# RoPE for mixer C: even/odd-split head layout with an on-chip partition swap by DMA, and the host-side weight, norm and table layout that goes with it

A Trainium2 kernel in Tile, reviewed for correctness before it was run.

## The reference

~~~python
import math
import jax, jax.numpy as jnp
from jax import lax
import numpy as np
D_MODEL = 2048
BATCH = 1
SEQ = 512
DEPTH = 2
HEAD_DIM = 64
N_MIXERS = 4
MIX_WIDTH = D_MODEL
GROUP_WIDTH = MIX_WIDTH // N_MIXERS
GROUP_HEADS = GROUP_WIDTH // HEAD_DIM
A_KV_HEADS = 2
A_RADIUS = 128
C_KV_HEADS = 2
C_BLOCK = 128
ROPE_THETA = 10000.0
NA_ROWS = 8
NA_COLS = 16
D_CONFIGS = ((128, 1), (512, 4), (2048, 16))
GRID_W = 64
T5_BUCKETS = 32
T5_MAX_DIST = 1024
T5_HEADS = 2 * GROUP_HEADS
EPS = 1e-6
NEG = -1e30
KV_A = A_KV_HEADS * HEAD_DIM
KV_C = C_KV_HEADS * HEAD_DIM
SPLITS = (GROUP_WIDTH, KV_A, KV_A, GROUP_WIDTH,
          GROUP_WIDTH, GROUP_WIDTH, GROUP_WIDTH, GROUP_WIDTH,
          GROUP_WIDTH, KV_C, KV_C, GROUP_WIDTH,
          GROUP_WIDTH, GROUP_WIDTH, GROUP_WIDTH, GROUP_WIDTH)
IN_WIDTH = sum(SPLITS)
kernel_name = "hybrid_parallel_heads_bidir_encoder"
def rms_norm(x, w):
    xf = x.astype(jnp.float32)
    y = xf * lax.rsqrt(jnp.mean(xf * xf, axis=-1, keepdims=True) + EPS)
    return (y * w.astype(jnp.float32)).astype(x.dtype)
def t5_bucket(rel):
    half = T5_BUCKETS // 2
    exact = half // 2
    n = jnp.abs(rel)
    big = exact + (jnp.log(jnp.maximum(n, exact).astype(jnp.float32) / exact)
                   / math.log(T5_MAX_DIST / exact) * (half - exact)).astype(jnp.int32)
    big = jnp.minimum(big, half - 1)
    return jnp.where(rel > 0, half, 0) + jnp.where(n < exact, n, big)
def t5_window_bias(table, head_lo, blk, step):
    i = jnp.arange(blk)[:, None]
    c = jnp.arange(3 * blk)[None, :]
    rel = (c - blk - i) * step
    b = table.astype(jnp.float32)[t5_bucket(rel)][..., head_lo:head_lo + GROUP_HEADS]
    return jnp.transpose(b, (2, 0, 1))
def neighbour_blocks(x, blk):
    pad = [(0, 0), (blk, blk)] + [(0, 0)] * (x.ndim - 2)
    xp = jnp.pad(x, pad)
    nb = x.shape[1] // blk
    xb = xp.reshape(x.shape[0], nb + 2, blk, *x.shape[2:])
    return jnp.concatenate([xb[:, :-2], xb[:, 1:-1], xb[:, 2:]], axis=2)
def window_attention_stats(q, k, v, radius, bias):
    B, L, Hkv, G, dh = q.shape
    blk = radius
    Lp = -(-L // blk) * blk
    nb = Lp // blk
    qb = jnp.pad(q, [(0, 0), (0, Lp - L)] + [(0, 0)] * 3).reshape(B, nb, blk, Hkv, G, dh)
    padk = [(0, 0), (0, Lp - L)] + [(0, 0)] * 2
    kb = neighbour_blocks(jnp.pad(k, padk), blk)
    vb = neighbour_blocks(jnp.pad(v, padk), blk)
    s = jnp.einsum('bnqhgd,bnchd->bnhgqc', qb, kb).astype(jnp.float32) * dh ** -0.5 + bias
    qpos = jnp.arange(nb)[:, None, None] * blk + jnp.arange(blk)[None, :, None]
    kpos = jnp.arange(nb)[:, None, None] * blk + jnp.arange(3 * blk)[None, None, :] - blk
    valid = (jnp.abs(kpos - qpos) <= radius) & (kpos >= 0) & (kpos < L)
    s = jnp.where(valid[None, :, None, None], s, NEG)
    m = jnp.max(s, axis=-1)
    p = jnp.exp(s - m[..., None])
    l = jnp.sum(p, axis=-1)
    o = jnp.einsum('bnhgqc,bnchd->bnqhgd', p.astype(v.dtype), vb).astype(jnp.float32)
    o = o.reshape(B, Lp, Hkv, G, dh)[:, :L]
    m = jnp.transpose(m, (0, 1, 4, 2, 3)).reshape(B, Lp, Hkv, G)[:, :L]
    l = jnp.transpose(l, (0, 1, 4, 2, 3)).reshape(B, Lp, Hkv, G)[:, :L]
    return m, l, o
def mixer_window_sink(q, k, v, sink, bias):
    B, L = q.shape[:2]
    G = GROUP_HEADS // A_KV_HEADS
    qh = q.reshape(B, L, A_KV_HEADS, G, HEAD_DIM)
    kh = k.reshape(B, L, A_KV_HEADS, HEAD_DIM)
    vh = v.reshape(B, L, A_KV_HEADS, HEAD_DIM)
    m, l, o = window_attention_stats(qh, kh, vh, A_RADIUS, bias)
    sk = sink.astype(jnp.float32).reshape(A_KV_HEADS, G)
    m2 = jnp.maximum(m, sk)
    a = jnp.exp(m - m2)
    den = l * a + jnp.exp(sk - m2)
    out = o * (a / den)[..., None]
    return out.reshape(B, L, GROUP_WIDTH).astype(q.dtype)
def mixer_neighbourhood(q, k, v, rpb):
    B, L = q.shape[:2]
    H = GROUP_HEADS
    rows = L // GRID_W
    kr = min(NA_ROWS, rows)
    qg = q.reshape(B, rows, GRID_W, H, HEAD_DIM)
    kg = k.reshape(B, rows, GRID_W, H, HEAD_DIM)
    vg = v.reshape(B, rows, GRID_W, H, HEAD_DIM)
    cols = jnp.arange(GRID_W)
    col_start = jnp.clip(cols - NA_COLS // 2, 0, GRID_W - NA_COLS)
    col_idx = col_start[:, None] + jnp.arange(NA_COLS)[None, :]
    dc = col_idx - cols[:, None] + (NA_COLS - 1)
    rpb = rpb.astype(jnp.float32)
    def one_row(args):
        q_row, r = args
        start = jnp.clip(r - kr // 2, 0, rows - kr)
        kband = lax.dynamic_slice_in_dim(kg, start, kr, axis=1)[:, :, col_idx]
        vband = lax.dynamic_slice_in_dim(vg, start, kr, axis=1)[:, :, col_idx]
        dr = start + jnp.arange(kr) - r + (NA_ROWS - 1)
        bias = rpb[:, dr[None, :, None], dc[:, None, :]]
        s = jnp.einsum('bwhd,brwjhd->bhwrj', q_row, kband).astype(jnp.float32) * HEAD_DIM ** -0.5
        p = jax.nn.softmax(s + bias[None], axis=(-2, -1))
        return jnp.einsum('bhwrj,brwjhd->bwhd', p.astype(v.dtype), vband)
    out = lax.map(one_row, (jnp.moveaxis(qg, 1, 0), jnp.arange(rows)))
    return jnp.moveaxis(out, 0, 1).reshape(B, L, GROUP_WIDTH)
def axial_rope_tables(L):
    t = jnp.arange(L)
    row = (t // GRID_W).astype(jnp.float32)
    col = (t % GRID_W).astype(jnp.float32)
    axis_dim = HEAD_DIM // 2
    inv = ROPE_THETA ** (-jnp.arange(0, axis_dim, 2, dtype=jnp.float32) / axis_dim)
    ang = jnp.concatenate([row[:, None] * inv[None], col[:, None] * inv[None]], axis=-1)
    return jnp.cos(ang), jnp.sin(ang)
def apply_rope(x, cos, sin):
    xf = x.astype(jnp.float32).reshape(*x.shape[:-1], HEAD_DIM // 2, 2)
    x0, x1 = xf[..., 0], xf[..., 1]
    c = cos[None, :, None]
    s = sin[None, :, None]
    out = jnp.stack([x0 * c - x1 * s, x0 * s + x1 * c], axis=-1)
    return out.reshape(x.shape).astype(x.dtype)
def mixer_axial_dense(q, k, v, q_scale, k_scale, cos, sin):
    B, L = q.shape[:2]
    G = GROUP_HEADS // C_KV_HEADS
    qh = rms_norm(q.reshape(B, L, GROUP_HEADS, HEAD_DIM), q_scale)
    kh = rms_norm(k.reshape(B, L, C_KV_HEADS, HEAD_DIM), k_scale)
    qh = apply_rope(qh, cos, sin).reshape(B, L, C_KV_HEADS, G, HEAD_DIM)
    kh = apply_rope(kh, cos, sin)
    vh = v.reshape(B, L, C_KV_HEADS, HEAD_DIM)
    nb = L // C_BLOCK
    qb = jnp.moveaxis(qh.reshape(B, nb, C_BLOCK, C_KV_HEADS, G, HEAD_DIM), 1, 0)
    def one_block(qblk):
        s = jnp.einsum('bqhgd,bkhd->bhgqk', qblk, kh).astype(jnp.float32) * HEAD_DIM ** -0.5
        p = jax.nn.softmax(s, axis=-1)
        return jnp.einsum('bhgqk,bkhd->bqhgd', p.astype(vh.dtype), vh)
    out = lax.map(one_block, qb)
    return jnp.moveaxis(out, 0, 1).reshape(B, L, GROUP_WIDTH)
def mixer_dilated(q, k, v, biases):
    B, L = q.shape[:2]
    H = GROUP_HEADS
    ms, ls, os_ = [], [], []
    for (window, dil), bias in zip(D_CONFIGS, biases):
        radius = window // 2 // dil
        def to_sub(t):
            return (t.reshape(B, L // dil, dil, H, HEAD_DIM).transpose(0, 2, 1, 3, 4)
                    .reshape(B * dil, L // dil, H, HEAD_DIM))
        def from_sub(t):
            return t.reshape(B, dil, L // dil, *t.shape[2:]).swapaxes(1, 2).reshape(B, L, *t.shape[2:])
        m, l, o = window_attention_stats(to_sub(q)[:, :, :, None], to_sub(k), to_sub(v), radius, bias)
        ms.append(from_sub(m))
        ls.append(from_sub(l))
        os_.append(from_sub(o))
    mmax = jnp.maximum(jnp.maximum(ms[0], ms[1]), ms[2])
    scales = [jnp.exp(m - mmax) for m in ms]
    num = os_[0] * scales[0][..., None] + os_[1] * scales[1][..., None] + os_[2] * scales[2][..., None]
    den = ls[0] * scales[0] + ls[1] * scales[1] + ls[2] * scales[2]
    return (num / den[..., None]).reshape(B, L, GROUP_WIDTH).astype(q.dtype)
def setup_inputs(seed: int = 0) -> dict:
    key = jax.random.key(seed)
    ks = jax.random.split(key, 13)
    D = D_MODEL
    nrm = jax.random.normal
    f32 = jnp.float32
    return {
        "x": nrm(ks[0], (BATCH, SEQ, D), f32),
        "c": nrm(ks[1], (BATCH, D), f32),
        "w_ada": nrm(ks[2], (DEPTH, D, 3 * D), f32) * (0.5 * D ** -0.5),
        "b_ada": 0.02 * nrm(ks[3], (DEPTH, 3 * D), f32),
        "norm_w": 1.0 + 0.02 * nrm(ks[4], (DEPTH, D), f32),
        "w_in": nrm(ks[5], (DEPTH, D, IN_WIDTH), f32) * D ** -0.5,
        "w_out": nrm(ks[6], (DEPTH, MIX_WIDTH, D), f32) * MIX_WIDTH ** -0.5,
        "attn_sink": nrm(ks[7], (DEPTH, GROUP_HEADS), f32),
        "na_rpb": 0.1 * nrm(ks[8], (DEPTH, GROUP_HEADS, 2 * NA_ROWS - 1, 2 * NA_COLS - 1), f32),
        "q_norm_w": 1.0 + 0.02 * nrm(ks[9], (DEPTH, HEAD_DIM), f32),
        "k_norm_w": 1.0 + 0.02 * nrm(ks[10], (DEPTH, HEAD_DIM), f32),
        "t5_table": 0.1 * nrm(ks[11], (T5_BUCKETS, T5_HEADS), f32),
        "final_norm_w": 1.0 + 0.02 * nrm(ks[12], (D,), f32),
    }
def reference(x, c, w_ada, b_ada, norm_w, w_in, w_out, attn_sink, na_rpb, q_norm_w, k_norm_w,
              t5_table, final_norm_w):
    B, L, _ = x.shape
    g_a = GROUP_HEADS // A_KV_HEADS
    bias_a = t5_window_bias(t5_table, 0, A_RADIUS, 1).reshape(A_KV_HEADS, g_a, A_RADIUS, 3 * A_RADIUS)
    bias_d = tuple(t5_window_bias(t5_table, GROUP_HEADS, w // 2 // d, d)[:, None] for (w, d) in D_CONFIGS)
    cos, sin = axial_rope_tables(L)
    offsets = [sum(SPLITS[:j + 1]) for j in range(len(SPLITS) - 1)]
    cond = jax.nn.silu(c)
    for i in range(DEPTH):
        mod = cond @ w_ada[i] + b_ada[i]
        shift, scale, gate = jnp.split(mod, 3, axis=-1)
        h = rms_norm(x, norm_w[i]) * (1 + scale[:, None]) + shift[:, None]
        proj = h @ w_in[i]
        (q_a, k_a, v_a, z_a, q_b, k_b, v_b, z_b,
         q_c, k_c, v_c, z_c, q_d, k_d, v_d, z_d) = jnp.split(proj, offsets, axis=-1)
        y_a = mixer_window_sink(q_a, k_a, v_a, attn_sink[i], bias_a)
        y_b = mixer_neighbourhood(q_b, k_b, v_b, na_rpb[i])
        y_c = mixer_axial_dense(q_c, k_c, v_c, q_norm_w[i], k_norm_w[i], cos, sin)
        y_d = mixer_dilated(q_d, k_d, v_d, bias_d)
        y = jnp.concatenate([y_a * jax.nn.silu(z_a), y_b * jax.nn.silu(z_b),
                             y_c * jax.nn.silu(z_c), y_d * jax.nn.silu(z_d)], axis=-1)
        x = x + gate[:, None] * (y @ w_out[i])
    return rms_norm(x, final_norm_w)
_drawn_inputs = setup_inputs
def setup_inputs(seed=0):
    import zlib
    import numpy as np
    out = dict(_drawn_inputs(seed))
    spreads = {}
    factors = {'b_ada': 6.084,
     'norm_w': 8.0,
     'attn_sink': 8.0,
     'na_rpb': 8.0,
     'q_norm_w': 8.0,
     'k_norm_w': 8.0,
     't5_table': 8.0,
     'final_norm_w': 2.907}
    for name, (base, spread) in spreads.items():
        noise = np.random.default_rng([zlib.crc32(name.encode()), seed]).standard_normal(out[name].shape)
        drawn = base * np.exp(spread * noise) if base else spread * noise
        out[name] = __import__('jax').numpy.asarray(drawn.astype(out[name].dtype))
    for name, factor in factors.items():
        out[name] = (out[name] * factor).astype(out[name].dtype)
    return out
~~~

## The kernel before

This version passed the check below.

Parts that the change does not touch are left out, as marked.

~~~python
import math
from collections import defaultdict, deque
from contextlib import ExitStack
import numpy as np
import concourse.bass as bass
import concourse.tile as tile
from concourse import mybir
F32 = mybir.dt.float32
F32R = mybir.dt.float32r
I32 = mybir.dt.int32
AF = mybir.ActivationFunctionType
ALU = mybir.AluOpType
AX = mybir.AxisListType
D, L, NL, KT, NIN = 2048, 512, 2, 16, 52
NEG = -1e30
EPS = 1e-6
GW = 8
HALVED = (0, 3)
ALL, HALVES = slice(0, 512), (slice(0, 256), slice(256, 512))
NSTEP = (NL * (NIN + 16) + sum(HALVED)) * KT
NGRP = NSTEP // GW
MIX = "ABCD"
BASE = {"A": 0, "B": 1280, "C": 3328, "D": 4608}
OFFS = {
    "A": {"q": 0, "k": 512, "v": 640, "z": 768},
    "B": {"q": 0, "k": 512, "v": 1024, "z": 1536},
    "C": {"q": 0, "k": 512, "v": 640, "z": 768},
    "D": {"q": 0, "k": 512, "v": 1024, "z": 1536},
}
ORDER = (
    "kA0 vA0 qA0 qA1 qA2 qA3 zA0 zA1 zA2 zA3 zC0 zC1 zC2 zC3 zB0 kC0 zB1 vC0 qC0 qC1 qC2 zB3 "
    "qC3 zB2 kB0 vB0 qB0 kB1 vB1 qB1 zD0 kB2 vB2 qB2 kB3 vB3 qB3 kD0 vD0 qD0 kD1 vD1 qD1 kD2 "
    "vD2 qD2 kD3 qD3 vD3 zD3 zD1 zD2"
).split()
BUFS = {"P": 4, "tmp": 4, "b4": 11, "qs": 6}
FIRST = (16, 4)
KEPT = 6
RES = 4
RES_C = 3
ORDERED = 1
MAJOR = 1
WARM = (3, 3)
WB = 4
WST = 3
EV = (1, 96, 4, 1, 5)
K2 = (6, 112)
DEPTH0 = 4
DEFER = (2, 3)
MERGE = (0, 0, 0, 0, 0, 3)
GROUPS = ((0,), (1, 2), (3, 4, 5), (6, 7, 8, 9), (10, 11, 12, 13), (14, 15))
NP, TP, LP, VP = (0, 1), (1, 0), (0, 1), (1, 2)
THR = (2000, 1200)
MAGIC = float(0x5F3759DF)
def col0(name):
    kind, m, j = name[0], name[1], int(name[2])
    return BASE[m] + OFFS[m][kind] + 128 * j
class Ring:
    def __init__(self, pool, tag, shape, bufs):
        self.pool, self.tag, self.shape, self.bufs, self.free = pool, tag, shape, bufs, bufs
        self.n = 0
    def get(self, shape=None, dt=F32):
        assert self.free > 0, self.tag
        self.free -= 1
        self.n += 1
        return self.pool.tile(shape or self.shape, dt, name=f"{self.tag}{self.n}", tag=self.tag, bufs=self.bufs)
    def put(self, n=1):
        self.free += n
        assert self.free <= self.bufs, self.tag
class Meter:
    def __init__(self, eng, fixed, per):
        self.eng, self.fixed, self.per, self.ns = eng, fixed, per, 0.0
    def __getattr__(self, name):
        f = getattr(self.eng, name)
        def call(*a, **k):
            o = k["out"] if "out" in k else a[0]
            self.ns += self.fixed + self.per * math.prod(o.shape[1:])
            return f(*a, **k)
        return call
class Core:
    def __init__(self, nc):
        self.nc = nc
        self.vector, self.scalar, self.tensor = Meter(nc.vector, 100, 1.04), Meter(nc.scalar, 190, 0.72), Meter(nc.tensor, 0, 0.42)
        self.gpsimd, self.sync = nc.gpsimd, nc.sync
class Trunk:
    def __init__(self, tc, io):
        self.tc, self.nc, self.io = tc, Core(tc.nc), io
        self.lag = 0.0
# ... lines 88 to 93 left out
        self.treq = deque()
        self.ps_free = 8
        self.busy = 0
        self.ready = set()
# ... lines 98 to 109 left out
    def run_pos(self, p):
        self.pos = p
        for g in self.agenda.pop((self.s, p), ()):
            self.later(g)
    def slot(self, steps, late=None):
        self.s += 1
        v0, p0 = self.nc.vector.ns, self.nc.tensor.ns
        self.run_pos(0)
        if steps:
            self.group_start()
        self.load_T()
        if self.units and self.lag < THR[0] and self.unit_ready(self.units[0]):
            self.start(self.unit(self.units.popleft()))
        for i in range(4):
            if i:
                self.run_pos(i)
            if i == 1 and self.evq:
                self.start(self.evq.popleft())
            if i < len(steps):
# ... lines 129 to 132 left out
        if self.lag < THR[1]:
            self.ada_tick()
        self.lag = max(0.0, self.lag + (self.nc.vector.ns - v0) - max(1000, self.nc.tensor.ns - p0))
    def idle(self):
        self.nidle = getattr(self, "nidle", 0) + 1
        assert self.nidle < 2000, "no progress"
        self.slot([])
    def w_dma(self, g):
# ... lines 141 to 143 left out
        t = self.r_wst.get()
        self.nc.sync.dma_start(t, self.io["w"][g])
        self.wst[g] = t
        self.wdma += 1
    def w_conv(self, q):
# ... lines 149 to 153 left out
        h = self.p.tile([128, 512], F32R, name=f"wh{q}", tag="wh", bufs=WB)
        lo = self.p.tile([128, 512], F32R, name=f"wl{q}", tag="wl", bufs=WB)
# ... lines 156 to 162 left out
    def group_start(self):
# ... lines 164 to 170 left out
        while self.wdma < NGRP and self.r_wst.free:
            self.w_dma(self.wdma)
    def step(self, key, ps, kt, hh, hl, first, last, post=None, late=None):
        if callable(ps):
            ps = ps()
# ... lines 176 to 191 left out
    def new_ps(self, name):
        assert self.ps_free > 0
        self.ps_free -= 1
        return self.pp.tile([128, 512], F32, name=name, tag="ps", bufs=8)
    def end_ps(self, n=1):
        self.ps_free += n
        assert self.ps_free <= 8
# ... lines 199 to 205 left out
    def ada_do(self):
# ... lines 207 to 210 left out
        nc.vector.tensor_tensor_reduce(
            out=t, in0=t, in1=self.cond[:, hf * 1024:(hf + 1) * 1024], scale=0.5,
            scalar=h1 if hf else self.vec["bada"][:, l * 48 + c:l * 48 + c + 1],
            op0=ALU.mult, op1=ALU.add, accum_out=self.mod[l][:, c:c + 1] if hf else h1)
        self.r_b4.put()
        self.ada_done += 1
    def ada_tick(self):
        if self.ada_every is None:
            return
        if self.s - self.ada_last >= self.ada_every and self.ada_done < self.ada_upto and self.ada_t:
            self.ada_do()
            self.ada_last = self.s
        if self.ada_issued < self.ada_upto:
            self.ada_dma(2)
        elif self.ada_issued < K2[1] and self.r_b4.free > K2[0]:
            self.ada_upto = self.ada_issued + 1
            self.ada_dma(2)
    def ada_flush(self, upto):
        while self.ada_done < upto:
            if not self.ada_t:
                self.ada_dma(2)
            self.ada_do()
    def rsqrt(self, src, n, mean, out_scale, out, eng=None):
        nc, v = self.nc, self.nc.vector
        w = self.p.tile([128, 3, 16], F32, name=f"rs{self.uid()}", tag="rs", bufs=2)
        ms, y, t = w[:, 0, :n], w[:, 1, :n], w[:, 2, :n]
        v.tensor_scalar(ms, src, mean, EPS, op0=ALU.mult, op1=ALU.add)
        v.tensor_scalar(y.bitcast(I32), ms.bitcast(I32), 1, None, op0=ALU.logical_shift_right)
        v.tensor_scalar(y.bitcast(I32), y.bitcast(I32), -1.0, MAGIC, op0=ALU.mult, op1=ALU.add)
        for k in range(3 if eng else 0):
            eng.tensor_tensor(t, y, y, op=ALU.mult)
            eng.tensor_tensor(t, t, ms, op=ALU.mult)
            eng.tensor_scalar(t, t, -0.5, 1.5, op0=ALU.mult, op1=ALU.add)
            eng.tensor_tensor(out if k == 2 and out_scale == 1.0 else y, y, t, op=ALU.mult)
        v = eng or v
        for k in range(0 if eng else 3):
            v.scalar_tensor_tensor(t, y, -0.5, y, op0=ALU.mult, op1=ALU.mult)
            v.tensor_tensor(t, t, ms, op=ALU.mult)
            v.scalar_tensor_tensor(out if k == 2 and out_scale == 1.0 else y, t, 1.5, y, op0=ALU.add, op1=ALU.mult)
        if out_scale != 1.0:
            v.tensor_scalar(out, y, out_scale, None, op0=ALU.mult)
    def uid(self):
        self._uid = getattr(self, "_uid", 0) + 1
        return self._uid
    def tmp(self, shape=None, dt=F32):
        return self.r_tmp.get(shape, dt)
    def rms_rows(self, between=(), cs=slice(0, 512), warm=True):
        nc = self.nc
        ps, pb = self.new_ps(f"cs{self.uid()}"), self.new_ps(f"rb{self.uid()}")
        js = list(range(cs.start // 128, cs.stop // 128))
        for t in (self.ssq, self.sq_last):
            for j in js:
                nc.tensor.matmul(ps[:, j:j + 1], t[:, j * 128:(j + 1) * 128], self.ones,
                                 start=t is self.ssq and j == js[0], stop=t is self.sq_last and j == js[-1])
        if warm:
            self.keep_warm(pb[:, cs], [self.sq_last[:, cs]] * WARM[1])
# ... lines 267 to 269 left out
        r = self.p.tile([128, 16], F32, name=f"rr{self.uid()}", tag="rr", bufs=2)
        self.rsqrt(ps[:, js[0]:js[-1] + 1], len(js), 1.0 / D, 1.0, r[:, js[0]:js[-1] + 1])
        self.end_ps()
        for f in between:
            f()
        for j in js:
            nc.tensor.matmul(pb[:, j * 128:(j + 1) * 128], r[:, j:j + 1].to_broadcast([128, 128]), self.ident,
                             start=True, stop=True)
        return pb
    def keep_warm(self, ps, tiles):
        for t in tiles:
            self.nc.tensor.matmul(ps, self.ident, t, start=True, stop=True)
    def rms_keep(self, pb, cs=slice(0, 512)):
        self.r_P.free -= 1
        rb = self.p.tile([128, 512], F32, name=f"rstd{self.uid()}", tag="P", bufs=self.r_P.bufs)
        self.nc.vector.tensor_copy(rb[:, cs], pb[:, cs])
        self.end_ps()
        return rb
    def add_square(self, x, k, cs=slice(0, 512)):
        nc = self.nc
        if k == 0:
            self.ssq = self.r_b4.get([128, 512])
            nc.scalar.activation(self.ssq, x, AF.Square)
            return
        t = self.tmp()
        nc.scalar.activation(t[:, cs], x[:, cs], AF.Square)
        if k == KT - 1:
            self.sq_last = t
            return
        nc.vector.tensor_tensor(self.ssq, self.ssq, t, op=ALU.add)
        self.r_tmp.put()
    def setup(self):
        nc, io, p = self.nc, self.io, self.p
        names = (("c", 16), ("nw", 32), ("bada", 96), ("qw", 2), ("kw", 2), ("fw", 16), ("sink", 16))
        vt = p.tile([128, sum(n for _, n in names)], F32, name="vec")
        nc.sync.dma_start(vt, io["vec"])
        self.vec, o = {}, 0
        for n, k in names:
            self.vec[n] = vt[:, o:o + k]
            o += k
        ct = p.tile([128, 128 + 128 + 112 + 2 + 1], F32, name="cst")
        nc.sync.dma_start(ct, io["cst"])
        self.ident, self.rot, self.maskb, self.bones = ct[:, :128], ct[:, 128:256], ct[:, 256:368], ct[:, 368:370]
        self.ones = ct[:, 370:371]
        self.x = []
        for k in range(KT):
            t = p.tile([128, 512], F32, name=f"x{k}", tag="y", bufs=16)
            nc.sync.dma_start(t, io["xT"][k * 128:(k + 1) * 128, :])
            self.x.append(t)
        self.ada_seq = []
        for k in range(KT):
            self.ada_seq += [(0, 16 + k, 0), (0, 16 + k, 1), (0, k, 0), (0, k, 1)]
        self.ada_seq += [(0, 32 + k, hf) for k in range(KT) for hf in range(2)]
        self.ada_seq += [(1, k, hf) for k in range(48) for hf in range(2)]
        self.ada_issued = self.ada_done = 0
        self.ada_t = deque()
        self.ada_every = None
        self.ada_last = 0
        self.ada_keep = 0
        self.ada_dma(4)
        self.wst, self.wc, self.wdma, self.wcn = {}, {}, 0, 0
        for g in range(2):
            self.w_dma(g)
        self.half1 = p.tile([128, 48], F32, name="half1")
        self.mod = [p.tile([128, 48], F32, name=f"mod{l}") for l in range(NL)]
        self.am = [p.tile([128, 16], F32, name=f"am{l}") for l in range(NL)]
        self.nsink = p.tile([128, 16], F32, name="nsink")
        self.ccol = p.tile([128, 16], F32, name="ccol")
        self.cond = p.tile([128, D], F32, name="cond")
        self.cos = p.tile([128, 512], F32, name="cos")
        self.sin = p.tile([128, 512], F32, name="sin")
        nc.scalar.activation(self.ccol, self.vec["c"], AF.Tanh, scale=0.5)
        nc.vector.scalar_tensor_tensor(self.ccol, self.ccol, 1.0, self.vec["c"], op0=ALU.add, op1=ALU.mult)
        nc.vector.tensor_scalar(self.nsink, self.vec["sink"], -1.0, None, op0=ALU.mult)
        rows = [self.new_ps(f"cr{q}") for q in range(4)]
        for q in range(KT):
            nc.tensor.matmul(rows[q // 4][:, (q % 4) * 128:(q % 4 + 1) * 128], self.ccol[:, q:q + 1].to_broadcast([128, 128]),
                             self.ident, start=True, stop=True)
        for k in range(KT):
            self.add_square(self.x[k], k)
            if k % 4 == 3:
                q = k // 4
                nc.scalar.activation(self.cond[:, q * 512:(q + 1) * 512], rows[q], AF.Copy)
        self.end_ps(4)
        ps = self.new_ps("warm")
        self.keep_warm(ps, self.x[KT - WARM[0]:KT])
        self.end_ps()
        self.ada_do()
        self.ada_do()
        self.rstd = self.rms_rows((self.ada_do, self.ada_do, lambda: self.ada_am(0)))
        self.ada_dma(DEPTH0)
    def tables(self):
        nc, io, p = self.nc, self.io, self.p
        self.gtab = self.dp.tile([16, 16, 1024], F32, name="gtab")
        self.btab = self.dp.tile([NL, 128, 15 * 112], F32, name="btab")
        nc.sync.dma_start(self.cos, io["cos"])
        nc.sync.dma_start(self.sin, io["sin"])
        tt = p.tile([32, 16], F32, name="t5")
        nc.sync.dma_start(tt, io["t5"])
        for hf in range(2):
            cs = slice(hf * 512, (hf + 1) * 512)
            while self.r_tmp.free < 3:
                yield 1, 4
            oh, gm = self.tmp(), self.tmp()
            nc.sync.dma_start(oh[0:32, :], io["onehot"][:, cs])
            nc.sync.dma_start(gm[0:16, :], io["gmask"][:, cs])
            yield 2, 4
            while not self.ps_free:
                yield 1, 4
            ps = self.new_ps(f"g{hf}")
            nc.tensor.matmul(ps[:16, :], tt, oh[0:32, :], start=True, stop=True)
            nc.vector.tensor_tensor(gm[0:16, :], ps[:16, :], gm[0:16, :], op=ALU.add)
            self.end_ps()
            yield 1, 4
            nc.sync.dma_start(self.gtab[:, :, cs], gm[0:16, None, :].to_broadcast([16, 16, 512]))
            self.r_tmp.put(2)
        self.ready |= set("AD")
        for l in range(NL):
            for r0, n in ((0, 8), (8, 7)):
                while self.r_tmp.free < 3:
                    yield 1, 4
                raw = self.tmp([128, 8, 48])
                nc.sync.dma_start(raw[:, :n], io["rpb"][l, :, r0:r0 + n, :])
                yield 2, 4
                while not self.r_T.free:
                    yield 1, 4
                out = self.r_T.get([128, 8, 112])
                for o, i0, w in ((0, 16, 32), (32, 0, 48), (80, 0, 32)):
                    nc.gpsimd.tensor_tensor(out[:, :n, o:o + w], raw[:, :n, i0:i0 + w],
                                            self.maskb[:, None, o:o + w].to_broadcast([128, n, w]), op=ALU.add)
                yield 2, 4
                nc.sync.dma_start(self.btab[l, :, r0 * 112:(r0 + n) * 112],
                                  out[:, :n, :].rearrange("p a b -> p (a b)"))
                self.r_tmp.put()
                self.r_T.put()
        self.ready.add("B")
    def ada_am(self, k):
        self.nc.vector.scalar_tensor_tensor(self.am[0][:, k:k + 1], self.mod[0][:, 16 + k:17 + k], 1.0,
                                            self.vec["nw"][:, k:k + 1], op0=ALU.add, op1=ALU.mult)
    def make_h(self, l, k):
        nc = self.nc
        sh = self.mod[l][:, k:k + 1]
        t = self.tmp()
        nc.vector.scalar_tensor_tensor(t, self.x[k], self.am[l][:, k:k + 1], self.rstd, op0=ALU.mult, op1=ALU.mult)
        hh = self.p.tile([128, 512], F32R, name=f"hh{l}_{k}", tag="hh", bufs=16)
        hl = self.p.tile([128, 512], F32R, name=f"hl{l}_{k}", tag="hl", bufs=16)
# ... lines 416 to 427 left out
    def first_proj(self):
# ... lines 429 to 434 left out
        def store():
            if len(self.h) > spare[0]:
                spare[0] += 1
                return p.tile([128, 512], F32, name=f"part{self.uid()}", tag="y", bufs=16), None
# ... lines 439 to 550 left out
    def split_y(self, n):
        nc = self.nc
        while n and self.hfree and self.ydone:
# ... lines 554 to 558 left out
            hh = self.p.tile([128, 512], F32R, name=f"yh{i}", tag="hh", bufs=16)
            hl = self.p.tile([128, 512], F32R, name=f"yl{i}", tag="hl", bufs=16)
# ... lines 561 to 593 left out
    def x_out(self, l, j, ps, cs=ALL):
# ... lines 595 to 601 left out
        if cs.start == 0:
            self.x[j] = self.p.tile([128, 512], F32, name=f"xn{l}_{j}", tag="y", bufs=16)
# ... lines 604 to 628 left out
    def open_proj(self, l, name):
        while self.ps_free < (1 if self.s < 8 else 3):
            self.idle()
        return self.new_ps(f"pj{l}{name}")
    def evac(self, l, name, ps, rel=None):
        rel = rel or self.end_ps
        kind, m, j = name[0], name[1], int(name[2])
# ... lines 636 to 679 left out
    def split_k(self, m, j, src):
# ... lines 681 to 688 left out
        for hh in range(2):
            a, b = self.halves(hh)
            for o in (a, b):
                yield (0 if not hh and o == a else 1), 3
                nc.vector.tensor_tensor(kk[hh][o, 1], src[a], kk[hh][a, 0].bitcast(F32), op=ALU.subtract)
        for hh in range(2):
            self.kk[m, hh if m in "AC" else 2 * j + hh] = [kk[hh], 16 if m in "AC" else 4]
    def ev_k(self, m, j, ps, rel):
        while self.r_b4.free < 2 + RES:
            yield 1, 1
        yield from self.split_k(m, j, ps)
        rel()
    def ev_v(self, m, j, ps, rel):
        nc = self.nc
        while self.r_tmp.free < 2 or self.r_b4.free < 1 + (RES_C if m in "AC" else RES):
            yield 1, 1
        t = self.tmp()
# ... lines 706 to 712 left out
        yield 1, 1
        while self.ps_free < 1:
            yield 1, 1
        pt = self.new_ps(f"vt{self.uid()}")
        for k in range(4):
            nc.tensor.transpose(pt[:, k * 128:(k + 1) * 128], t[:, k * 128:(k + 1) * 128], self.ident)
        self.r_tmp.put()
        pv = pt.rearrange("p (k h d) -> p k h d", k=4, h=2)
# ... lines 721 to 723 left out
        nc.vector.tensor_tensor(v[:, :, :, 1, :], pv, v[:, :, :, 0, :].bitcast(F32), op=ALU.subtract)
        self.end_ps()
        self.v[m, j] = [v, 16 if m in "AC" else 4]
    def ev_z(self, m, j, ps, rel):
        nc = self.nc
        k = 4 * MIX.index(m) + j
        while self.r_tmp.free < 3:
            yield 1, 1
        t = self.tmp()
# ... lines 733 to 735 left out
        if not st[1]:
            y = self.ytile(k)
            nc.vector.scalar_tensor_tensor(y, t, 1.0, ps, op0=ALU.add, op1=ALU.mult)
            rel()
        else:
            nc.vector.scalar_tensor_tensor(t, t, 1.0, ps, op0=ALU.add, op1=ALU.mult)
            rel()
            yield 1, 3
            y = self.ytile(k)
            if len(st[1]) == 4:
                nc.vector.tensor_tensor(y, y, t, op=ALU.mult)
            else:
                for hh in range(2):
                    for pr in range(2):
                        a = slice(64 * hh, 64 * hh + 64)
                        vw = (lambda w: self.b_view(w[a], pr)) if m == "B" else (lambda w: w[a, pr * 256:pr * 256 + 256])
                        if (hh, pr) in st[1]:
                            nc.vector.tensor_tensor(vw(y), vw(y), vw(t), op=ALU.mult)
                        else:
                            nc.vector.tensor_copy(vw(y), vw(t))
        self.r_tmp.put()
        st[0].add("z")
        self.y_check(k)
    def ytile(self, k):
        if k not in self.y:
            self.y[k] = self.p.tile([128, 512], F32, name=f"y{self.uid()}", tag="y", bufs=16)
        return self.y[k]
    def y_check(self, k):
        z, o = self.yst[k]
        if z and len(o) == 4:
            self.ydone.append(k)
    @staticmethod
    def b_view(w, pr):
        return w.rearrange("p (r c w) -> p c w r", c=4, r=8)[:, 2 * pr:2 * pr + 2]
    def ev_rope(self, l, kind, j, ps, rel):
        nc = self.nc
        while self.r_tmp.free < 3:
            yield 1, 1
        w = self.vec["qw" if kind == "q" else "kw"][:, l:l + 1]
        sq, qw, tr = self.tmp(), self.tmp(), self.tmp()
        nc.scalar.activation(sq, ps, AF.Square)
        nc.scalar.activation(qw, ps, AF.Copy, scale=w)
        rel()
        yield 1, 1
        while self.ps_free < 2:
            yield 1, 1
        st = self.new_ps(f"st{self.uid()}")
        for i in range(4):
            nc.tensor.matmul(st[:, 2 * i:2 * i + 2], sq[:, i * 128:(i + 1) * 128], self.bones, start=True, stop=True)
        r = self.p.tile([128, 16], F32, name=f"rq{self.uid()}", tag="rq", bufs=6)
        pr = self.new_ps(f"ro{self.uid()}")
        nc.tensor.matmul(pr, self.rot, qw, start=True, stop=True)
        self.r_tmp.put()
        yield 0, 3
        self.rsqrt(st[:, :8], 8, 1.0 / 64, 0.125 if kind == "q" else 1.0, r[:, :8], nc.gpsimd)
        nc.vector.tensor_tensor(tr, pr, self.sin, op=ALU.mult)
        self.end_ps(2)
        yield 1, 3
        nc.vector.tensor_tensor(qw, qw, self.cos, op=ALU.mult)
        nc.vector.tensor_tensor(tr, tr, qw, op=ALU.add)
        self.r_tmp.put()
        yield 1, 1
        if kind == "q":
            while self.r_qs.free < 2:
                yield 1, 1
            qs = [self.r_qs.get(dt=F32R) for _ in range(2)]
            for hh in range(2):
                a, b = self.halves(hh)
                nc.scalar.activation(qs[hh][a], tr[a], AF.Copy)
            for hh in range(2):
                yield hh, 3
                a, b = self.halves(hh)
                nc.vector.tensor_tensor(qs[hh][b], tr[a], qs[hh][a].bitcast(F32), op=ALU.subtract)
            self.rq[j] = r
            self.r_tmp.put()
            self.push_heads(l, "C", j, qs)
            return
        while self.ps_free < 1:
            yield 1, 1
        pb = self.new_ps(f"kb{self.uid()}")
        for i in range(4):
            for hh in range(2):
                nc.tensor.matmul(pb[64 * hh:64 * hh + 64, i * 128:(i + 1) * 128],
                                 r[:, 2 * i + hh:2 * i + hh + 1].to_broadcast([128, 64]), self.ident,
                                 start=True, stop=True)
        yield 0, 3
        nc.vector.tensor_tensor(tr, pb, tr, op=ALU.mult)
        self.end_ps()
        yield 1, 1
        while self.r_b4.free < 2 + RES_C:
            yield 1, 1
        yield from self.split_k("C", 0, tr)
        self.r_tmp.put()
    def load_T(self):
        nc = self.nc
        while self.treq and self.r_T.free and self.treq[0]["m"] in self.ready:
            head = self.treq.popleft()
            l, m, h = head["l"], head["m"], head["h"]
            t = self.r_T.get()
            if m == "B":
                src = bass.AP(tensor=self.btab.tensor, offset=self.btab.offset + (l * 128 + h * 16) * 1680 + 7 * 112,
                              ap=[[1680, 16], [-112, 8], [1, 896]])
                nc.sync.dma_start(t, src)
            else:
                row, off, w = (h, 383, 384) if m == "A" else (8 + h, 127, 896)
                src = bass.AP(tensor=self.gtab.tensor, offset=self.gtab.offset + row * 16384 + off,
                              ap=[[1016, 16], [-1, 8], [1, w]])
                nc.sync.dma_start(t[:, :w], src)
            head["T"] = t
    def unit_ready(self, u):
# ... lines 846 to 848 left out
        vj = 0 if m in "AC" else h // 2
        if (m, kv) not in self.kk or (m, vj) not in self.v or (m != "C" and "T" not in head):
            return False
        if self.r_P.free < 1 or self.ps_free < 1 or (m == "B" and self.r_tmp.free < 1):
            return False
        return True
    def unit(self, u):
        nc = self.nc
# ... lines 857 to 866 left out
        n, k0 = 128 * nk, kts[0]
        sp = self.new_ps(f"s{self.uid()}")
        sm = self.p.tile([128, 8], F32, name=f"sm{self.uid()}", tag="sm", bufs=6)
        P = self.r_P.get()
# ... lines 871 to 875 left out
        qc = slice(i * 128, (i + 1) * 128)
        nc.tensor.matmul(sv, q[:, qc], keys(kk[:, 0]), start=True, stop=False)
        nc.tensor.matmul(sv, q[:, qc], keys(kk[:, 1]), start=False, stop=True)
        self.kk[kvk][1] -= 1
        if not self.kk[kvk][1]:
# ... lines 881 to 885 left out
        if m == "C":
            rq = self.rq[h // 2][:, 2 * i + par:2 * i + par + 1]
            nc.vector.tensor_reduce(sm[:, 0:1], sp, axis=AX.X, op=ALU.max, negate=True)
            nc.vector.tensor_tensor(sm[:, 1:2], sm[:, 0:1], rq, op=ALU.mult)
            nc.scalar.activation(P, sp, AF.Exp, bias=sm[:, 1:2], scale=rq, accum_out=sm[:, 2:3])
        else:
            T = head["T"]
# ... lines 893 to 897 left out
            else:
                o = 0 if i == 0 else 80 if i == 3 else 32
                E = self.tmp()
# ... lines 901 to 928 left out
        pth, ptl = head["pt"]
        pt = self.new_ps(f"pt{self.uid()}").rearrange("p (k q) -> p k q", k=4)
        for t in range(nk):
            nc.tensor.transpose(pt[:, kts[t], :], P[:, t * 128:(t + 1) * 128], self.ident)
        self.r_P.put()
        ks, oc = slice(k0, k0 + nk), slice((i % 2) * 128, (i % 2) * 128 + 128)
        nc.scalar.activation(pth[:, ks, oc], pt[:, ks, :], AF.Copy)
        yield LP
        nc.vector.tensor_tensor(ptl[:, ks, oc], pt[:, ks, :], pth[:, ks, oc].bitcast(F32), op=ALU.subtract)
        self.end_ps()
        if i % 2 == 0:
            return
        yield VP
        while self.ps_free < 1:
            yield 1, VP[1]
        pr = i // 2
        op = self.new_ps(f"o{self.uid()}")[:, :256]
        if m in "CD":
            ranges = [(k, 0, 256) for k in range(4)]
        elif pr == 0:
            ranges = [(0, 0, 256), (1, 0, 256), (2, 128, 256)]
        else:
            ranges = [(2, 0, 256), (3, 0, 256), (1, 0, 128)]
        v = self.v[vk][0]
        for x, (k, c0, c1) in enumerate(ranges):
            w = v[:, k, vi].rearrange("p a d -> p (a d)")
            nc.tensor.matmul(op[:, c0:c1], w, pth[:, k, c0:c1], start=x == 0, stop=False)
            nc.tensor.matmul(op[:, c0:c1], w, ptl[:, k, c0:c1], start=False, stop=x == len(ranges) - 1)
        self.r_b4.put(2)
        self.v[vk][1] -= 1
# ... lines 959 to 963 left out
        y = self.ytile(k)
        yv = self.b_view(y[a], pr) if m == "B" else y[a, pr * 256:pr * 256 + 256]
        if st[0]:
            o = self.p.tile([128, 256], F32, name=f"ot{self.uid()}", tag="ot", bufs=2)
            nc.scalar.activation(o[a], op[b], AF.Copy)
            nc.vector.tensor_tensor(o[a], op[a], o[a], op=ALU.add)
            ov = o[a].rearrange("p (c w r) -> p c w r", c=2, r=8) if m == "B" else o[a]
            nc.vector.tensor_tensor(yv, yv, ov, op=ALU.mult)
        else:
            fold = (lambda w: w.rearrange("p (c w r) -> p c w r", c=2, r=8)) if m == "B" else (lambda w: w)
            nc.scalar.activation(yv, fold(op[b]), AF.Copy)
            nc.vector.tensor_tensor(yv, fold(op[a]), yv, op=ALU.add)
        self.end_ps()
        st[1].add((par, pr))
        self.y_check(k)
    def run(self):
        tc, nc = self.tc, self.nc
        with tc.tile_pool(name="p", bufs=1) as p, tc.tile_pool(name="pp", bufs=8, space=bass.MemoryType.PSUM) as pp, \
                tc.tile_pool(name="dp", bufs=1, space=bass.MemoryType.DRAM) as dp:
# ... lines 983 to 990 left out
            self.xs = dp.tile([D, L], F32, name="xs")
# ... lines 992 to 994 left out
            self.setup()
            for l in range(NL):
                if l:
                    self.ada_flush(64 + 32 + 64)
                    nc.vector.scalar_tensor_tensor(self.am[l], self.mod[l][:, 16:32], 1.0,
                                                   self.vec["nw"][:, 16 * l:16 * l + 16], op0=ALU.add, op1=ALU.mult)
                    self.rstd = self.rms_rows()
                self.in_proj(l)
                self.ada_flush_gate(l)
                self.out_proj(l)
        assert len(self.steps) == NSTEP
        return self.steps
    def ada_flush_gate(self, l):
        self.ada_flush(96 if l == 0 else len(self.ada_seq))
def bucket_onehot():
    d = np.arange(-511, 513)
    n = np.abs(d)
    big = 8 + (np.log(np.maximum(n, 8).astype(np.float32) / np.float32(8)).astype(np.float32)
               / np.float32(math.log(1024 / 8)) * np.float32(8)).astype(np.int32)
    b = np.where(d > 0, 16, 0) + np.where(n < 8, n, np.minimum(big, 15))
    return (b[None, :] == np.arange(32)[:, None]).astype(np.float32), d
def constants():
    onehot, d = bucket_onehot()
    n = np.abs(d)
    gmask = np.zeros((16, 1024), np.float32)
    gmask[:8] = np.where(n <= 128, 0.0, NEG)
    cnt = (n <= 64).astype(int) + ((n <= 256) & (n % 4 == 0)) + (n % 16 == 0)
    gmask[8:] = np.where(cnt > 0, np.log(np.maximum(cnt, 1)), NEG)
    dw = np.arange(16)[:, None]
    mb = np.full((16, 112), NEG, np.float32)
    for o, blk, w0, n_ in ((0, 0, 0, 32), (32, 1, 0, 48), (80, 3, 32, 32)):
        w = 16 * blk + dw
        key = (w0 if blk != 1 else 0) + np.arange(n_)[None, :]
        st = np.clip(w - 8, 0, 48)
        mb[:, o:o + n_] = np.where((key >= st) & (key < st + 16), 0.0, NEG)
    rot = np.zeros((128, 128), np.float32)
    for i in range(0, 128, 2):
        rot[i + 1, i] = -1.0
        rot[i, i + 1] = 1.0
    bones = np.zeros((128, 2), np.float32)
    bones[:64, 0] = 1.0
    bones[64:, 1] = 1.0
    cst = np.concatenate([np.eye(128, dtype=np.float32), rot, np.tile(mb, (8, 1)), bones,
                          np.ones((128, 1), np.float32)], 1)
    t = np.arange(L)
    inv = (np.float32(10000.0) ** (-np.arange(0, 32, 2, dtype=np.float32) / np.float32(32))).astype(np.float32)
    ang = np.concatenate([(t // 64).astype(np.float32)[:, None] * inv, (t % 64).astype(np.float32)[:, None] * inv], 1)
    idx = (np.arange(128) % 64) // 2
    return {"onehot": onehot, "gmask": gmask, "cst": np.ascontiguousarray(cst.astype(np.float32)),
            "cos": np.ascontiguousarray(np.cos(ang).astype(np.float32).T[idx]),
            "sin": np.ascontiguousarray(np.sin(ang).astype(np.float32).T[idx])}
def lay_out(inp, steps):
    g = {k: np.asarray(v) for k, v in inp.items()}
    w = np.empty((NSTEP, 128, 128), np.float32)
    for s, (mat, l, t, k) in enumerate(steps):
        c = col0(t) if mat == "in" else 128 * t
        w[s] = g["w_in" if mat == "in" else "w_out"][l, k * 128:(k + 1) * 128, c:c + 128]
    pad = np.zeros((NL, 8, 15, 63), np.float32)
    pad[..., 16:47] = g["na_rpb"]
    rpb = np.stack([pad[..., 15 - dw:63 - dw] for dw in range(16)], 2)
    cols = lambda a: a.reshape(a.shape[0], -1, 128).transpose(2, 0, 1).reshape(128, -1)
    vec = np.concatenate([
        cols(g["c"]), cols(g["norm_w"]), cols(g["b_ada"]), np.tile(g["q_norm_w"], (1, 2)).T, np.tile(g["k_norm_w"], (1, 2)).T,
        cols(g["final_norm_w"][None]), np.broadcast_to(g["attn_sink"].reshape(1, 16), (128, 16))], 1)
    wada = np.ascontiguousarray(g["w_ada"].reshape(NL, 2, 1024, 48, 128).transpose(0, 3, 1, 4, 2))
    arrays = {
        "w": np.ascontiguousarray(w.reshape(NGRP, GW, 128, 128).transpose(0, 2, 1, 3)).reshape(NGRP, 128, GW * 128),
        "wada": wada,
        "xT": np.ascontiguousarray(g["x"][0].T),
        "c": np.ascontiguousarray(g["c"]),
        "vec": np.ascontiguousarray(vec),
        "rpb": np.ascontiguousarray(rpb.reshape(NL, 128, 15, 48)),
        "t5": np.ascontiguousarray(g["t5_table"]),
    }
    arrays.update(constants())
    return arrays
SHAPES = {"w": (NGRP, 128, GW * 128), "wada": (NL, 48, 2, 128, 1024), "xT": (D, L), "c": (1, D), "vec": (128, 180),
          "rpb": (NL, 128, 15, 48), "t5": (32, 16), "onehot": (32, 1024), "gmask": (16, 1024), "cst": (128, 371),
          "cos": (128, 512), "sin": (128, 512)}
def build():
    import concourse.bacc as bacc
    nc = bacc.Bacc("TRN2", target_bir_lowering=False, num_devices=1, dynamic_dma_scratch_size=1024)
    io = {n: nc.dram_tensor(n, s, F32, kind="ExternalInput").ap() for n, s in SHAPES.items()}
    io["out"] = nc.dram_tensor("out", (D, L), F32, kind="ExternalOutput").ap()
    with tile.TileContext(nc) as tc:
        steps = Trunk(tc, io).run()
    return nc, steps
def kernel(**inputs):
    from concourse.bass_utils import run_bass_kernel_spmd
    nc, steps = build()
    r = run_bass_kernel_spmd(nc, [lay_out(inputs, steps)], core_ids=[0])
    return np.ascontiguousarray(r.results[0]["out"].T).reshape(1, L, D)
~~~

## The change

The rotary embedding of mixer C no longer multiplies by a 128×128 rotation matrix on the TensorEngine. The host lays out the q and k columns of mixer C with the 32 even elements of each head first and the 32 odd ones after, so that a rotary partner sits 32 partitions away. Four small SBUF-to-SBUF DMAs then fetch the partners, and the sign of the rotation is folded into the sine table. This saves an fp32 matmul and a PSUM bank per tile, and it shrinks the constant tensor.

~~~diff
--- before.py
+++ after.py
@@ -50,8 +50,9 @@
 GROUPS = ((0,), (1, 2), (3, 4, 5), (6, 7, 8, 9), (10, 11, 12, 13), (14, 15))
 NP, TP, LP, VP = (0, 1), (1, 0), (0, 1), (1, 2)
 THR = (2000, 1200)
 MAGIC = float(0x5F3759DF)
+PAIRS = np.arange(128).reshape(2, 32, 2).transpose(0, 2, 1).reshape(-1)
 def col0(name):
     kind, m, j = name[0], name[1], int(name[2])
     return BASE[m] + OFFS[m][kind] + 128 * j
 class Ring:
@@ -306,12 +307,12 @@
         self.vec, o = {}, 0
         for n, k in names:
             self.vec[n] = vt[:, o:o + k]
             o += k
-        ct = p.tile([128, 128 + 128 + 112 + 2 + 1], F32, name="cst")
+        ct = p.tile([128, 128 + 112 + 2 + 1], F32, name="cst")
         nc.sync.dma_start(ct, io["cst"])
-        self.ident, self.rot, self.maskb, self.bones = ct[:, :128], ct[:, 128:256], ct[:, 256:368], ct[:, 368:370]
-        self.ones = ct[:, 370:371]
+        self.ident, self.maskb, self.bones = ct[:, :128], ct[:, 128:240], ct[:, 240:242]
+        self.ones = ct[:, 242:243]
         self.x = []
         for k in range(KT):
             t = p.tile([128, 512], F32, name=f"x{k}", tag="y", bufs=16)
             nc.sync.dma_start(t, io["xT"][k * 128:(k + 1) * 128, :])
@@ -775,23 +776,23 @@
         sq, qw, tr = self.tmp(), self.tmp(), self.tmp()
         nc.scalar.activation(sq, ps, AF.Square)
         nc.scalar.activation(qw, ps, AF.Copy, scale=w)
         rel()
+        for o in range(0, 128, 32):
+            nc.sync.dma_start(tr[o:o + 32], qw[o ^ 32:(o ^ 32) + 32])
         yield 1, 1
-        while self.ps_free < 2:
+        while self.ps_free < 1:
             yield 1, 1
         st = self.new_ps(f"st{self.uid()}")
         for i in range(4):
             nc.tensor.matmul(st[:, 2 * i:2 * i + 2], sq[:, i * 128:(i + 1) * 128], self.bones, start=True, stop=True)
         r = self.p.tile([128, 16], F32, name=f"rq{self.uid()}", tag="rq", bufs=6)
-        pr = self.new_ps(f"ro{self.uid()}")
-        nc.tensor.matmul(pr, self.rot, qw, start=True, stop=True)
         self.r_tmp.put()
         yield 0, 3
         self.rsqrt(st[:, :8], 8, 1.0 / 64, 0.125 if kind == "q" else 1.0, r[:, :8], nc.gpsimd)
-        nc.vector.tensor_tensor(tr, pr, self.sin, op=ALU.mult)
-        self.end_ps(2)
+        self.end_ps()
         yield 1, 3
+        nc.vector.tensor_tensor(tr, tr, self.sin, op=ALU.mult)
         nc.vector.tensor_tensor(qw, qw, self.cos, op=ALU.mult)
         nc.vector.tensor_tensor(tr, tr, qw, op=ALU.add)
         self.r_tmp.put()
         yield 1, 1
@@ -1026,36 +1027,33 @@
         w = 16 * blk + dw
         key = (w0 if blk != 1 else 0) + np.arange(n_)[None, :]
         st = np.clip(w - 8, 0, 48)
         mb[:, o:o + n_] = np.where((key >= st) & (key < st + 16), 0.0, NEG)
-    rot = np.zeros((128, 128), np.float32)
-    for i in range(0, 128, 2):
-        rot[i + 1, i] = -1.0
-        rot[i, i + 1] = 1.0
     bones = np.zeros((128, 2), np.float32)
     bones[:64, 0] = 1.0
     bones[64:, 1] = 1.0
-    cst = np.concatenate([np.eye(128, dtype=np.float32), rot, np.tile(mb, (8, 1)), bones,
+    cst = np.concatenate([np.eye(128, dtype=np.float32), np.tile(mb, (8, 1)), bones,
                           np.ones((128, 1), np.float32)], 1)
     t = np.arange(L)
     inv = (np.float32(10000.0) ** (-np.arange(0, 32, 2, dtype=np.float32) / np.float32(32))).astype(np.float32)
     ang = np.concatenate([(t // 64).astype(np.float32)[:, None] * inv, (t % 64).astype(np.float32)[:, None] * inv], 1)
-    idx = (np.arange(128) % 64) // 2
+    idx = np.arange(128) % 32
+    sign = np.where(np.arange(128) % 64 < 32, np.float32(-1), np.float32(1))[:, None]
     return {"onehot": onehot, "gmask": gmask, "cst": np.ascontiguousarray(cst.astype(np.float32)),
             "cos": np.ascontiguousarray(np.cos(ang).astype(np.float32).T[idx]),
-            "sin": np.ascontiguousarray(np.sin(ang).astype(np.float32).T[idx])}
+            "sin": np.ascontiguousarray(np.sin(ang).astype(np.float32).T[idx] * sign)}
 def lay_out(inp, steps):
     g = {k: np.asarray(v) for k, v in inp.items()}
     w = np.empty((NSTEP, 128, 128), np.float32)
     for s, (mat, l, t, k) in enumerate(steps):
-        c = col0(t) if mat == "in" else 128 * t
-        w[s] = g["w_in" if mat == "in" else "w_out"][l, k * 128:(k + 1) * 128, c:c + 128]
+        c = (col0(t) if mat == "in" else 128 * t) + (PAIRS if mat == "in" and t[:2] in ("qC", "kC") else np.arange(128))
+        w[s] = g["w_in" if mat == "in" else "w_out"][l, k * 128:(k + 1) * 128, c]
     pad = np.zeros((NL, 8, 15, 63), np.float32)
     pad[..., 16:47] = g["na_rpb"]
     rpb = np.stack([pad[..., 15 - dw:63 - dw] for dw in range(16)], 2)
     cols = lambda a: a.reshape(a.shape[0], -1, 128).transpose(2, 0, 1).reshape(128, -1)
     vec = np.concatenate([
-        cols(g["c"]), cols(g["norm_w"]), cols(g["b_ada"]), np.tile(g["q_norm_w"], (1, 2)).T, np.tile(g["k_norm_w"], (1, 2)).T,
+        cols(g["c"]), cols(g["norm_w"]), cols(g["b_ada"]), np.tile(g["q_norm_w"], (1, 2)).T[PAIRS], np.tile(g["k_norm_w"], (1, 2)).T[PAIRS],
         cols(g["final_norm_w"][None]), np.broadcast_to(g["attn_sink"].reshape(1, 16), (128, 16))], 1)
     wada = np.ascontiguousarray(g["w_ada"].reshape(NL, 2, 1024, 48, 128).transpose(0, 3, 1, 4, 2))
     arrays = {
         "w": np.ascontiguousarray(w.reshape(NGRP, GW, 128, 128).transpose(0, 2, 1, 3)).reshape(NGRP, 128, GW * 128),
@@ -1068,9 +1066,9 @@
     }
     arrays.update(constants())
     return arrays
 SHAPES = {"w": (NGRP, 128, GW * 128), "wada": (NL, 48, 2, 128, 1024), "xT": (D, L), "c": (1, D), "vec": (128, 180),
-          "rpb": (NL, 128, 15, 48), "t5": (32, 16), "onehot": (32, 1024), "gmask": (16, 1024), "cst": (128, 371),
+          "rpb": (NL, 128, 15, 48), "t5": (32, 16), "onehot": (32, 1024), "gmask": (16, 1024), "cst": (128, 243),
           "cos": (128, 512), "sin": (128, 512)}
 def build():
     import concourse.bacc as bacc
     nc = bacc.Bacc("TRN2", target_bir_lowering=False, num_devices=1, dynamic_dma_scratch_size=1024)
~~~

## The check

The check is the build for the chip, then a run in the instruction-level simulator with its race detector on. The run must end, and the outputs must be finite and agree with the reference within bounds. The ways it can end:

A. it passes
B. a data race: two accesses to the same memory (SBUF, PSUM or DRAM) that nothing orders, a PSUM bank conflict among them
C. a semaphore race: a wait that different increments can meet, or an increment or clear that is not ordered with a wait and can change what the wait sees
D. deadlock or hang: instructions wait on each other for ever, whether the build finds the cycle, the simulator stops, or the run times out
E. NaN or inf turns up in an output or on the way
F. wrong values: finite, but they differ from the reference by more than the check allows
G. a read of memory that was never written or still holds another tile's data, or an access out of bounds
H. the build refuses the kernel: no space, an operand or instruction that the hardware rules do not allow, or a check of the builder such as low-precision accumulation
I. the chip stops the program with an error

## The review, before the run

**Host weight packing (least trusted).** The new lines are `c = (col0(t) if mat == "in" else 128 * t) + (PAIRS if ... else np.arange(128))` and `w[s] = g[...][l, k * 128:(k + 1) * 128, c]`.

`c` used to be a Python int and the last index was the slice `c:c + 128`. Now `c` is an integer array in every step, because the fallback is `np.arange(128)`.

The index tuple is therefore (integer, slice, array). NumPy counts the integer `l` as an advanced index once an array is present. When advanced indices are separated by a slice, their broadcast dimension goes first. The result has shape (columns, rows): `result[a, b] = W[l, 128k + b, c[a]]`.

The intended block is `w[s][b, a]`, so each block is stored transposed. Both sides are 128, so the assignment raises nothing.

No later line undoes this. `w.reshape(NGRP, GW, 128, 128).transpose(0, 2, 1, 3)` is unchanged and still takes axis 2 as the contraction row. The device receives transposed 128×128 blocks for all of `w_in` and `w_out`, in both layers and all four mixers. Indexing `[l][rows][:, c]`, or keeping a slice for the rows and permuting afterwards, would have kept the orientation.

The damage is finite. Transposed Gaussian blocks give projections of similar size, the softmaxes remain normalised, and the final norm is bounded. The output is a plausible tensor unrelated to the reference.

**Permutation algebra.** `PAIRS[64h + 32p + i] = 64h + 2i + p`. Row 64h+i holds x0 and row 64h+32+i holds x1. The partner is at `o ^ 32`, which is what the four DMAs copy: 0↔32 and 64↔96. The sign is −1 for `p % 64 < 32`, giving x0·c − x1·s, and +1 otherwise, giving x1·c + x0·s. `idx = arange(128) % 32` is the pair index. All correct.

**Norm weights.** `np.tile(...).T[PAIRS]` permutes the 128 rows to match. It has a single advanced index, so nothing is transposed. `bones` sums whole heads, which the permutation preserves. q and k share the permutation, so their dot products are unchanged. v is not permuted.

**Constants.** The tensor is 128+112+2+1 = 243 columns wide. The slices 0:128, 128:240, 240:242 and 242:243 match the concatenation and `SHAPES`. `sin * sign` stays float32.

**Swap DMAs.** ScalarE writes `qw`, and the DMAs read it and write all 128 partitions of `tr` before `tensor_tensor(tr, tr, self.sin)` reads it. Tile derives those waits. The in-place `tensor_tensor(qw, qw, self.cos)` is a write after the DMA reads, and Tile tracks that too. Partitions are addressed through dim 0 and both sides are fp32, so an SP-issued copy is legal.

**Ring counts.** Three `tmp` tiles are taken behind `r_tmp.free < 3`. They are returned as before: `sq` after the statistics matmuls, `qw` after the add, `tr` at the end. First writes follow the order sq, qw, tr. Earlier users of a slot have all their instructions in earlier code, so the swap on the sync queue does not wait on something behind it.

**PSUM.** One `new_ps` for `st`, guarded by `ps_free < 1`. One `end_ps()` follows the VectorE read inside `rsqrt`. The `pr` bank is gone, along with its share of `end_ps(2)`. The counts balance.

**VectorE operands.** `tr`, `sin`, `qw` and `cos` all start at partition 0, so no two inputs start in different quadrants.

**Schedule.** Requiring one bank rather than two only loosens the wait. `len(self.steps) == NSTEP` does not depend on it.

The device side looks sound. The host packing does not.

A 3%, B 1%, C 0.5%, D 1.5%, E 1%, F 91%, G 0.5%, H 1%, I 0.5%.

Forecast: F.

## The result

The version gave wrong values.

~~~text
output 0 (1, 512, 2048): relative error 1.411e+00 (under 2e-2 is asked for); farthest at (0, 178, 1427): -22.8154296875 for 17.64374542236328
~~~

## The repair

A later version passed the same check. Against the failing version:

~~~diff
--- before.py
+++ after.py
@@ -1040,19 +1040,19 @@
     sign = np.where(np.arange(128) % 64 < 32, np.float32(-1), np.float32(1))[:, None]
     return {"onehot": onehot, "gmask": gmask, "cst": np.ascontiguousarray(cst.astype(np.float32)),
             "cos": np.ascontiguousarray(np.cos(ang).astype(np.float32).T[idx]),
             "sin": np.ascontiguousarray(np.sin(ang).astype(np.float32).T[idx] * sign)}
 def lay_out(inp, steps):
     g = {k: np.asarray(v) for k, v in inp.items()}
     w = np.empty((NSTEP, 128, 128), np.float32)
     for s, (mat, l, t, k) in enumerate(steps):
         c = (col0(t) if mat == "in" else 128 * t) + (PAIRS if mat == "in" and t[:2] in ("qC", "kC") else np.arange(128))
-        w[s] = g["w_in" if mat == "in" else "w_out"][l, k * 128:(k + 1) * 128, c]
+        w[s] = g["w_in" if mat == "in" else "w_out"][l][k * 128:(k + 1) * 128, c]
     pad = np.zeros((NL, 8, 15, 63), np.float32)
     pad[..., 16:47] = g["na_rpb"]
     rpb = np.stack([pad[..., 15 - dw:63 - dw] for dw in range(16)], 2)
     cols = lambda a: a.reshape(a.shape[0], -1, 128).transpose(2, 0, 1).reshape(128, -1)
     vec = np.concatenate([
         cols(g["c"]), cols(g["norm_w"]), cols(g["b_ada"]), np.tile(g["q_norm_w"], (1, 2)).T[PAIRS], np.tile(g["k_norm_w"], (1, 2)).T[PAIRS],
         cols(g["final_norm_w"][None]), np.broadcast_to(g["attn_sink"].reshape(1, 16), (128, 16))], 1)
     wada = np.ascontiguousarray(g["w_ada"].reshape(NL, 2, 1024, 48, 128).transpose(0, 3, 1, 4, 2))
     arrays = {
~~~

## Why

**The fault.** It lies in the host packing, in two new lines of `lay_out`. The first makes `c` an integer array for every step, because the fallback is `np.arange(128)`:

`c = (col0(t) if mat == "in" else 128 * t) + (PAIRS if mat == "in" and t[:2] in ("qC", "kC") else np.arange(128))`

The second indexes with it:

`w[s] = g["w_in" if mat == "in" else "w_out"][l, k * 128:(k + 1) * 128, c]`

The index is (integer `l`, slice, array `c`). Beside an array, NumPy treats `l` as an advanced index too. The two advanced indices are separated by a slice, so their broadcast dimension moves to the front. The result is `r[a, b] = W[l, 128k + b, c[a]]`, with columns first.

The block the device needs is `w[s][b, a] = W[l, 128k + b, c[a]]`, with contraction rows first. The old line, with the basic slice `c:c + 128`, gave exactly that. Both axes are 128, so the assignment raised nothing.

The later packing, `w.reshape(NGRP, GW, 128, 128).transpose(0, 2, 1, 3)`, is unchanged and still moves the row axis of each block to the partitions. It therefore put the output columns where the contraction rows belong.

**How the message arises.** Output element b of a tile becomes a sum over a of `W[128k + b, c[a]]` times row `128k + a` of the step's input (h for `w_in`, the gated mixer output for `w_out`), accumulated over k. It should be a sum over rows for a fixed column. This hits all `NSTEP` blocks of `w_in` and `w_out`, for all four mixers and both layers, not only the `qC` and `kC` tiles that the change was about.

The numbers stay finite: the weights are the same values in other places, and the final norm rescales each token. Two uncorrelated outputs of equal size differ by about √2 ≈ 1.414 in relative norm. The tool does not say how it forms its relative error; read as a ratio of norms, its 1.411 is what one expects when almost nothing of the result matches. The farthest pair, -22.8 against 17.6, has the wrong sign but a similar size.

**The repair.** It changes one expression: `[l, k * 128:(k + 1) * 128, c]` becomes `[l][k * 128:(k + 1) * 128, c]`. `[l]` is now a separate basic index that returns a 2-D view. Only one advanced index remains, so its dimension stays in place and the block is again (rows, columns). The permuted or plain columns are then picked as intended.

This is a cure and not a way round the check: the values that reach the device are now the right ones. The repair has no other lines.

**What that clears.** The repaired version passed with the rest of the change untouched. The partner DMAs with `o ^ 32`, the signed sine table, `idx = np.arange(128) % 32`, the `[PAIRS]` on the norm weights, the 243-column constants and the reduced PSUM count were therefore not at fault.

**Not settled.** The share of the error due to each mixer or to `w_out` was not measured. No run shown transposed only some of the blocks.

## On a chip

The fault would do the same harm on a chip: the wrong blocks are built on the host by `lay_out` and passed in as the input `w`, so the hardware would multiply by transposed weights and return finite wrong values with no error. This rests on the kernel's code; no chip run is shown.

## The review in hindsight

The review forecast F and named the cause. The deciding step was to write out the index tuple as (integer, slice, array) and apply NumPy's rule, giving `result[a, b] = W[l, 128k + b, c[a]]`. It then checked that the unchanged `transpose(0, 2, 1, 3)` does not undo the swap. It also noticed that `np.arange(128)` makes every step use the array form, which spreads the damage beyond mixer C. Its first suggested remedy, `[l][rows][:, c]`, selects the same block as the repair does.

Its clearance of the permutation, sign, swap DMAs, ring counts and banks is borne out by the passing repair, which left those lines alone. Its description of a finite, plausible tensor unrelated to the reference fits the reported 1.411. No real flaw shows.

## What to carry to other kernels

When a slice in a NumPy index is replaced by an index array, write out the resulting axis order. An integer and an array separated by a slice put the array's dimension first, and a square block hides the transposition because the shapes still agree. Index the integer separately, as in `[l][rows, c]` with `rows` a slice. When a change alters layout on the host and the device together, check the packing for every tile, including those the change did not mean to touch.
